# A change to a kernel

A Trainium2 kernel in raw Bass. Each change is traced through the code before it is run; then its result is given, and at the end why.

## The inputs

From the reference program:

~~~python
D_MODEL = 1024
BATCH = 1
SEQ = 512
DEPTH = 2
CHUNK = 64
HEAD_DIM = 64
A_HEADS = 8
A_LEFT_CHUNKS = 8
A_BAND = (A_LEFT_CHUNKS + 1) * CHUNK
REL_CLIP = 128
A_WIDTH = A_HEADS * HEAD_DIM
B_HEADS = 8
B_KV_HEADS = 2
B_WINDOW = 128
B_LEFT_CHUNKS = B_WINDOW // CHUNK - 1
B_BAND = (B_LEFT_CHUNKS + 1) * CHUNK
B_WIDTH = B_HEADS * HEAD_DIM
B_KV_WIDTH = B_KV_HEADS * HEAD_DIM
N_BRANCHES = 2
IN_COLS = 3 * A_WIDTH + B_WIDTH + 2 * B_KV_WIDTH + N_BRANCHES * D_MODEL
D_FF = 2816
N_EXPERTS = 8
TOP_K = 2
D_FF_EXPERT = 1408
N_DENSE = (DEPTH + 1) // 2
N_MOE = DEPTH // 2
EPS = 1e-6
NEG_INF = -1e30
kernel_name = "hybrid_chunk_relpos_swa_sink_moe"
_drawn_inputs = setup_inputs
def setup_inputs(seed: int = 0) -> dict:
    key = jax.random.key(seed)
    ks = jax.random.split(key, 20)
    def nrm(k, shape, scale):
        return jax.random.normal(k, shape, jnp.float32) * scale
    return {
        "x": nrm(ks[0], (BATCH, SEQ, D_MODEL), 1.0),
        "norm_mix": 1.0 + nrm(ks[1], (DEPTH, D_MODEL), 0.05),
        "w_in": nrm(ks[2], (DEPTH, D_MODEL, IN_COLS), D_MODEL ** -0.5),
        "b_gate": nrm(ks[3], (DEPTH, N_BRANCHES * D_MODEL), 0.1),
        "rel_bias": nrm(ks[4], (DEPTH, A_HEADS, 2 * REL_CLIP + 1), 0.1),
        "sinks": nrm(ks[5], (DEPTH, B_HEADS), 0.5),
        "w_branch_a": nrm(ks[6], (DEPTH, A_WIDTH, D_MODEL), A_WIDTH ** -0.5),
        "w_branch_b": nrm(ks[7], (DEPTH, B_WIDTH, D_MODEL), B_WIDTH ** -0.5),
        "w_out": nrm(ks[8], (DEPTH, D_MODEL, D_MODEL), D_MODEL ** -0.5),
        "norm_ffn": 1.0 + nrm(ks[9], (DEPTH, D_MODEL), 0.05),
        "ffn_w_gate": nrm(ks[10], (N_DENSE, D_MODEL, D_FF), D_MODEL ** -0.5),
        "ffn_w_up": nrm(ks[11], (N_DENSE, D_MODEL, D_FF), D_MODEL ** -0.5),
        "ffn_w_down": nrm(ks[12], (N_DENSE, D_FF, D_MODEL), D_FF ** -0.5),
        "w_router": nrm(ks[13], (N_MOE, D_MODEL, N_EXPERTS), D_MODEL ** -0.5),
        "moe_w_gate": nrm(ks[14], (N_MOE, N_EXPERTS, D_MODEL, D_FF_EXPERT), D_MODEL ** -0.5),
        "moe_w_up": nrm(ks[15], (N_MOE, N_EXPERTS, D_MODEL, D_FF_EXPERT), D_MODEL ** -0.5),
        "moe_w_down": nrm(ks[16], (N_MOE, N_EXPERTS, D_FF_EXPERT, D_MODEL), D_FF_EXPERT ** -0.5),
        "norm_final": 1.0 + nrm(ks[17], (D_MODEL,), 0.05),
    }
def setup_inputs(seed=0):
    import zlib
    import numpy as np
    out = dict(_drawn_inputs(seed))
    spreads = {}
    factors = {'b_gate': 3.989, 'rel_bias': 2.921, 'sinks': 3.804}
    for name, (base, spread) in spreads.items():
        noise = np.random.default_rng([zlib.crc32(name.encode()), seed]).standard_normal(out[name].shape)
        drawn = base * np.exp(spread * noise) if base else spread * noise
        out[name] = __import__('jax').numpy.asarray(drawn.astype(out[name].dtype))
    for name, factor in factors.items():
        out[name] = (out[name] * factor).astype(out[name].dtype)
    return out
~~~

## The kernel

This version passes the check below. Parts that the changes do not touch are left out, as marked.

~~~python
from contextlib import ExitStack
import concourse.bass as bass
from concourse import mybir
F32 = mybir.dt.float32
F32R = mybir.dt.float32r
BF16 = mybir.dt.bfloat16
U32 = mybir.dt.uint32
I32 = mybir.dt.int32
ALU = mybir.AluOpType
ACT = mybir.ActivationFunctionType
AX = mybir.AxisListType
P = 128
D = 1024
T = 512
DEPTH = 2
KD = D // P
# ... lines 17 to 19 left out
D_FF = 2816
KF = D_FF // P
# ... lines 22 to 26 left out
UNIT = 8 * P
RAW = 4
SPL = 2
# ... lines 30 to 34 left out
N_MIX = U_OUT + N_OUT
N_GU = 2 * KF
DOWN_TILES = (8, 8, 6)
N_DOWN = 3 * KD
N_FFN = N_GU + N_DOWN
# ... lines 40 to 48 stand in the diff
EXPERTS = 8
D_FFE = 1408
KFE = D_FFE // P
CHUNKS = (4, 4, 3)
N_DOWN_E = KFE + 1
M_RAW, M_SPL = 12, 6
M_UNITS = 8 * len(CHUNKS) + N_DOWN_E
M_EARLY = 7
SLOTS = 2
TAIL = 32
HALF = P // 2
CAP = P + TAIL
# ... lines 61 to 64 left out
def build_kernel(nc, xT, g_mix, w_in, b_gate, rel_ext, sinks, w_a, w_b, w_out, g_ffn, w_gu, w_down, w_router,
                 moe_gu, moe_down, g_ffn_row, g_final_row, out):
    ctx = ExitStack()
    with ctx:
        def sb(name, shape, dt=F32, where=ctx):
            return where.enter_context(nc.sbuf_tensor(name, shape, dt))
# ... lines 71 to 82 left out
        rms_inv = sb("rms_inv", [P, T])
        dense = ExitStack()
        xs = sb("xs", [P, KD, T], F32, dense)
        h_hi = sb("h_hi", [P, KD, T], F32R, dense)
        h_lo = sb("h_lo", [P, KD, T], F32R, dense)
        raw = sb("raw", [P, RAW, UNIT], F32, dense)
        w_hi = sb("w_hi", [P, SPL, UNIT], F32R, dense)
        w_lo = sb("w_lo", [P, SPL, UNIT], F32R, dense)
# ... lines 91 to 122 left out
        a_both = sb("a_both", [P, KF, 2, T], F32R, ffn)
        a_hi, a_lo = a_both[:, :, 0, :], a_both[:, :, 1, :]
        t_low = sb("t_low", [P, 9, 2, HALF_T], F32R, ffn)
        ffn.close()
# ... lines 127 to 134 stand in the diff
            return full[:, 6 + k, 0, :]
        def h_block(half, tokens):
# ... lines 137 to 151 left out
        before = sb("before", [P, P], BF16, routed)
# ... lines 153 to 168 left out
        expert = ExitStack()
        m_raw_last = sb("m_raw_last", [P, UNIT], F32, expert)
        m_hi_last = sb("m_hi_last", [P, UNIT], F32R, expert)
# ... lines 172 to 178 stand in the diff
        at_hi = sb("at_hi", [P, KFE, P], F32R, expert)
        at_lo = sb("at_lo", [P, KFE, P], F32R, expert)
        sb("expert_pad", [P, D - P], F32, expert)
        y_stage = sb("y_stage", [P, SLOTS, D], F32, expert)
# ... lines 183 to 193 left out
        def hi_of(u):
            return m_hi[:, u % M_SPL, :] if u % M_SPL < M_SPL - 1 else m_hi_last[:]
        def lo_part(u):
            return m_lo[:, u % M_SPL, :] if u % M_SPL < M_SPL - 1 else m_lo_last[:]
# ... lines 198 to 203 left out
        ps = ctx.enter_context(nc.psum_tensor("ps", [P, 8, T], F32))
        S_BANK, T_BANK, O_BANK, SUM_BANK = 2, 4, 6, 7
        SQ_BANK, IDLE_BANK = 2, 6
        UNIT_BANKS, LOGIT_BANK = (0, 1, 4, 5), 6
        raw_full = [sem(f"raw_full{i}") for i in range(RAW)]
        hi_ready, lo_ready = sem("hi_ready"), sem("lo_ready")
        unit_done = sem("unit_done")
# ... lines 211 to 219 left out
        gate_scaled, ffn_scaled = sem("gate_scaled"), sem("ffn_scaled")
# ... lines 221 to 228 left out
        silu_ready, act_ready, a_hi_ready, a_lo_ready = sem("silu_ready"), sem("act_ready"), sem("a_hi_ready"), sem("a_lo_ready")
        seven_hi, seven_lo, seven_done, sums_ready = sem("seven_hi"), sem("seven_lo"), sem("seven_done"), sem("sums_ready")
        t_full_ready, t_hi_ready, t_lo_ready = sem("t_full_ready"), sem("t_hi_ready"), sem("t_lo_ready")
        p1_kept, seven_sums, seven_lo_pool = sem("p1_kept"), sem("seven_sums"), sem("seven_lo_pool")
# ... lines 233 to 249 left out
        tail_clear, tail_moved, tail_summed, tail_up = sem("tail_clear"), sem("tail_moved"), sem("tail_summed"), sem("tail_up")
# ... lines 251 to 258 left out
        mixed, mix_step, sq_ready, root_ready, inv_ready, scaled, act_out, dve_out = sem("mixed"), sem("mix_step"), sem("sq_ready"), sem("root_ready"), sem("inv_ready"), sem("scaled"), sem("act_out"), sem("dve_out")
# ... lines 260 to 269 left out
        UNITS = list(expert_units())
# ... lines 271 to 274 left out
        GATE_BANKS, UP_BANKS = (0, 0, 0), (4, 4, 3)
# ... lines 276 to 307 left out
        OUT_PIECES = ((0, 0, D), (1, 0, D), (2, 0, D), (3, 0, T), (3, T, D))
        MORE_SEC = (ROUNDS - 1) * EXPERTS
        SCALED_EARLY = 3
        ALONE = 3
# ... lines 312 to 318 stand in the diff
            return at_both[:, c0:c1, 0:TAIL], at_both[:, c0:c1, HALF:HALF + TAIL]
        def used_columns(of, sl):
            return of if sl == 0 else of[:, :, 0:TAIL]
# ... lines 322 to 330 left out
        def own_blocks(s):
            st = step(s)
            nb, q = st["nk"] // P, s % 2
# ... lines 334 to 352 left out
        def unit_bank(u):
            return UNIT_BANKS[u % 4] if u < N_PROJ else u % 2
        def branch_banks(i):
# ... lines 356 to 384 stand in the diff
                kk, c0 = k + (0 if j == 0 else 4), HALF_T if j == 6 else 0
                return h_hi[:, kk, c0:c0 + HALF_T], h_lo[:, kk, c0:c0 + HALF_T]
            t = {1: 0, 2: 1, 3: 2, 5: 3}[j]
            hi, lo = t_split(t, k // 2)
            return hi[:, k % 2, :], lo[:, k % 2, :]
        def silu_of(f):
            return full[:, f, 0, :]
        def act_of(f):
            return full[:, f, 1, :]
# ... lines 394 to 400 stand in the diff
                          (1, 2), (1, 3), (1, 4), (1, 5), (1, 6), (1, 7))
        def halves(u):
            own, other = (slice(0, HD), slice(HD, P)), (slice(HD, P), slice(0, HD))
            if 4 <= u < 12:
                return [(own[g], q_both[:, 2 * (u - 4) + g, :], None, other[g]) for g in range(2)]
            hi, lo = (k_hi[:, 2 * u:2 * u + 2, :], k_lo[:, 2 * u:2 * u + 2, :]) if u < 4 else (kb_hi, kb_lo)
# ... lines 407 to 409 left out
            return q_both[:, hh // 2 * 2, :], q_both[:, hh // 2 * 2 + 1, :]
        block = ctx.enter_context(nc.Block())
# ... lines 412 to 422 stand in the diff
                src = moe_down if what == "down" else moe_gu[c]
                row = j if what == "down" else 4 * (what == "up") + j
                c0 = c if what == "down" else 0
                sp.dma_start(raw_of(u)[:, 0:cols], src[bass.ds(e, 1), row, :, c0:c0 + cols].rearrange("e p c -> p (e c)")
                             ).then_inc(m_full[u % M_RAW], 16)
            def load_x(k):
                sp.dma_start(xs[:, k, :], xT[:, k, :]).then_inc(x_in[k], 16)
            sp.dma_start(gains[:, 0:DEPTH, :], g_mix).then_inc(gains_in, 16)
# ... lines 431 to 438 left out
            sp.dma_start(bg[:], b_gate).then_inc(small_in, 16)
# ... lines 440 to 525 left out
        def _(pool):
# ... lines 527 to 553 left out
            def gate_lo(layer, g, half):
                n = MIX_START[layer] + U_GATE + g + 2
                c0, c1 = half * UNIT // 2, (half + 1) * UNIT // 2
                hi, lo = split_of(n, c0, c1)
# ... lines 558 to 592 left out
            def head_lo(layer, hh):
                H = layer * 2 * HEADS + hh
                r = step(4 * hh)["rows"]
                y_hi, y_lo = y_tiles(hh)
                pool.tensor_tensor(y_lo[r:r + HD, :], y_sum[r:r + HD, :], y_hi[r:r + HD, :].bitcast(F32),
# ... lines 598 to 629 stand in the diff
                double_keys(layer)
                bias_rows(layer * HEADS + 1)
# ... lines 632 to 650 left out
                if layer == 0:
                    pool.wait_ge(h32_ready, KD)
                    pool.wait_ge(t_full_ready, 2)
                    pool.tensor_tensor(t_full(2), h_block(0, second_half), h_block(0, first_half), ALU.subtract).then_inc(t_full_ready, 1)
# ... lines 655 to 671 stand in the diff
                ins.then_inc(pool_step, 1)
                pool.wait_ge(pool_step, steps[0])
# ... lines 674 to 765 left out
        def _(act_):
            A = act_
            def split_hi(n, cols=UNIT):
                A.wait_ge(raw_full[n % RAW], 16 * (n // RAW + 1))
                if n >= SPL:
                    A.wait_ge(unit_done, n - SPL + 1)
                A.activation(split_of(n, 0, cols)[0], raw[:, n % RAW, 0:cols], ACT.Copy).then_inc(hi_ready, 1)
# ... lines 773 to 829 left out
            for layer in range(DEPTH):
# ... lines 831 to 914 left out
                last = n0 + N_MIX
                warm_root()
                for u in range(N_OUT):
                    n = n0 + U_OUT + u
                    A.wait_ge(unit_done, n + 1)
                    if layer == DEPTH - 1 and n + 2 == last:
                        A.wait_ge(raw_full[last % RAW], 16 * (last // RAW + 1))
                        A.wait_ge(unit_done, last - SPL + 1)
                        A.activation(router_parts()[0], router_raw, ACT.Copy).then_inc(hi_ready, 1)
# ... lines 924 to 933 left out
                    if layer == DEPTH - 1:
                        for k in H32_AT[u]:
                            if k >= 2 and k % 2 == 0:
                                A.wait_ge(lo_ready, n0 + U_OUT + 5 + (k - 2) // 2 + 1)
# ... lines 938 to 944 stand in the diff
                            for k2 in range(2):
                                A.activation(t_split(t, k2)[0], t_pair(t, k2), ACT.Copy).then_inc(t_hi_ready, 1)
                    def silu(f):
                        A.wait_ge(ffn_scaled, f + 1)
                        A.activation(silu_of(f), silu_of(f), ACT.Silu).then_inc(silu_ready, 1)
# ... lines 950 to 998 stand in the diff
                        if (u + 2) % 3 == 2 and u + 2 < N_DOWN:
                            split_hi(n + 2, DOWN_TILES[2] * P)
                        else:
                            split_hi(n + 2)
# ... lines 1003 to 1011 left out
            A.wait_ge(unit_done, U_ROUTER + 1)
            A.activation(logits_T, ps[0:2 * EXPERTS, LOGIT_BANK, :], ACT.Copy).then_inc(logits_ready, 1)
# ... lines 1014 to 1021 left out
            expert_hi(16, M_SPL - 1)
# ... lines 1023 to 1035 stand in the diff
                                     ACT.Copy).then_inc(last_hi, 1)
                A.activation(warm[:], eps[:], ACT.Silu)
                for u in range(M_UNITS):
# ... lines 1039 to 1050 left out
                    for c in range(len(CHUNKS)):
                        nb, w = CHUNKS[c], CHUNKS[c] * P
# ... lines 1053 to 1064 left out
                    if u in TURNED_AT:
                        c = TURNED_AT[u]
                        nb = CHUNKS[c]
# ... lines 1068 to 1129 left out
        def _(V):
            def split_lo(n, cols=UNIT):
                V.wait_ge(hi_ready, n + 1)
                hi, lo = split_of(n, 0, cols)
                V.tensor_tensor(lo, raw[:, n % RAW, 0:cols], hi.bitcast(F32), ALU.subtract).then_inc(lo_ready, 1)
# ... lines 1135 to 1139 left out
            def lo_of(out, full, hi):
                return V.tensor_tensor(out, full, hi.bitcast(F32), ALU.subtract)
# ... lines 1142 to 1161 left out
            def scaled(out, bank):
                return V.tensor_tensor(out, ps[:, bank, :], rms_inv[:], ALU.mult)
# ... lines 1164 to 1182 left out
            for layer in range(DEPTH):
# ... lines 1184 to 1331 left out
                last = n0 + N_MIX
                for u in range(N_OUT):
                    n = n0 + U_OUT + u
                    V.wait_ge(unit_done, n + 1)
                    V.tensor_tensor(xs[:, u, :], xs[:, u, :], ps[:, T_BANK + n % 2, :], ALU.add).then_inc(x_updated, 1)
                    if layer == DEPTH - 1 and n + 2 == last:
                        V.wait_ge(hi_ready, last + 1)
                        V.tensor_tensor(router_parts()[1], router_raw, router_parts()[0].bitcast(F32), ALU.subtract).then_inc(lo_ready, 1)
# ... lines 1340 to 1346 left out
                        h_split_lo((norm_i + 1) * KD + u)
                    if layer == DEPTH - 1 and 2 <= u < 1 + M_SPL:
# ... lines 1349 to 1355 stand in the diff
                            for k2 in range(2):
                                V.wait_ge(t_hi_ready, 2 * t + k2 + 1)
                                hi, lo = t_split(t, k2)
                                lo_of(lo, t_pair(t, k2), hi).then_inc(t_lo_ready, 1)
                    def act_lo(f):
                        V.wait_ge(a_hi_ready, f + 1)
                        lo_of(a_lo[:, f, :], act_of(f), a_hi[:, f, :]).then_inc(a_lo_ready, 1)
# ... lines 1363 to 1425 stand in the diff
                            split_lo(n + 2, DOWN_TILES[2] * P)
                        else:
                            split_lo(n + 2)
                        if u % 3 == 2:
                            m = u // 3
                            V.wait_ge(unit_done, n + 1)
                            scaled(ps[:, m % 2, :], m % 2).then_inc(ffn_scaled, 1)
                            V.wait_ge(ffn_scaled, KF + m + 1)
# ... lines 1434 to 1526 left out
            V.tensor_tensor(r1[:, 10, :], first_[:, :, LAST], r1[:, 4, :], ALU.mult)
            link(V.tensor_tensor(r1[:, 11, :], second[:, :, LAST], r1[:, 5, :], ALU.mult))
            V.tensor_tensor(last_gate[:], r1[:, 10, :], r1[:, 11, :], ALU.add)
# ... lines 1530 to 1536 stand in the diff
            for sl in range(SLOTS):
                for t in range(TT):
                    hit_ins = V.tensor_scalar(last_hit[:, sl, t, :], numbers[:], last_row[:, sl, t:t + 1], None, ALU.is_equal)
            hit_ins.then_inc(last_rows_ready, 1)
            def mix(t, c, base):
# ... lines 1542 to 1544 left out
                V.scalar_tensor_tensor(out=x_rows[:, t, :], in0=y_of(t, c), scalar=r1[:, 4 + c, t:t + 1],
                                       in1=x_rows[:, t, :], op0=ALU.mult, op1=ALU.add).then_inc(premixed, 1)
            def section(i, first, slots, last=False):
                moves0 = T_MOVES * first
                for u in range(M_UNITS):
                    for c in range(len(CHUNKS)):
                        nb, w = CHUNKS[c], CHUNKS[c] * P
                        if u == CHUNK_END[c]["gate"] and slots > 1:
                            V.wait_ge(tail_moved, i * T_MOVES + (moves0 + 2 * c + 1))
# ... lines 1554 to 1575 left out
                    if u in TURNED_AT:
                        c = TURNED_AT[u]
                        nb = CHUNKS[c]
# ... lines 1579 to 1670 left out
        def _(E):
# ... lines 1672 to 1711 left out
            def x_unit(n, bank):
                unit_ready(n)
                for k in range(KD):
                    mm = h_part(n, bank, k)
                mm.then_inc(unit_done, 1)
# ... lines 1717 to 1750 left out
            for layer in range(DEPTH):
# ... lines 1752 to 1861 left out
                for j, (which, i) in enumerate(BRANCHES):
# ... lines 1863 to 1874 left out
                    mm.then_inc(unit_done, 1)
                def out_tiles(u, k0, k1):
# ... lines 1877 to 1882 left out
                    if k1 == KD:
                        mm.then_inc(unit_done, 1)
# ... lines 1885 to 1889 left out
                for u in range(2, N_OUT):
                    E.wait_ge(x_updated, 2 * layer * KD + u - 1)
# ... lines 1892 to 1905 stand in the diff
                        if j == 4:
# ... lines 1907 to 1927 stand in the diff
                        unit_ready(n)
                        if part == 0 and m >= 2:
                            E.wait_ge(x_updated, KD + m - 1)
                        for t in range(DOWN_TILES[part]):
                            f = 8 * part + t
                            if m == 0:
                                E.wait_ge(a_lo_ready, f + 1)
                            mm = tile_products(n, t, m % 2, a_hi[:, f, :], a_lo[:, f, :], f == 0, f == KF - 1)
                        mm.then_inc(unit_done, 1)
            E.sem_inc(at_turned, SLOTS)
            unit_ready(U_ROUTER)
            E.wait_ge(lo_ready, U_ROUTER + 1)
# ... lines 1940 to 1986 left out
            def one_pass(i, first, slots, turn_next=True, opening=False):
                def products(out, hi, lo, both, sl, x, u, lo_col, n, start, stop):
                    wh, wl = hi_of(u)[:, lo_col:lo_col + n], lo_part(u)[:, lo_col:lo_col + n]
                    if sl:
                        E.matmul(out, both[:, x, :], wh, start=start, stop=False)
                        return E.matmul(out, both[:, x, :], wl, start=False, stop=stop)
                    E.matmul(out, hi[:, x, :], wh, start=start, stop=False)
                    E.matmul(out, hi[:, x, :], wl, start=False, stop=False)
                    return E.matmul(out, lo[:, x, :], wh, start=False, stop=stop)
# ... lines 1996 to 2001 left out
                def token_products(u):
# ... lines 2003 to 2009 stand in the diff
                    what, c, j, cols = UNITS[u]
                    bank = (GATE_BANKS if what == "gate" else UP_BANKS)[c]
# ... lines 2012 to 2020 stand in the diff
                    if slots == 1:
# ... lines 2022 to 2129 left out
    A, Bw = 512, 512
    w_in = np.asarray(i["w_in"])
    o = np.cumsum([0, 512, 512, 512, 512, 128, 128, 2048])
    cols = lambda a, n: np.arange(a, a + n)
# ... lines 2134 to 2179 left out
~~~

## The check

Each version is built for the chip and then run in the instruction-level simulator with its race detector on. The run must end, and the outputs must be finite and agree with the reference within bounds. A version can fail by a data race, a semaphore race, a deadlock, NaN or inf, wrong values, a read of memory that it has not written, or a refusal by the build. The simulator fills memory that was never written with NaN and refuses most reads of bytes that still belong to an earlier tile. The race detector takes semaphore waits and drains, with what follows from them, as order. Queue order serves between TensorE's matmuls and transposes, except in the row-tile case below; on another engine it does not order a compute instruction's write after an earlier compute instruction's read, whatever the distance. It also counts as data races, when nothing orders them, two engines on one PSUM bank and 32-partition quadrant, reads included; two matmuls from different row tiles of one tiling mode into one bank and quadrant; and two Pool instructions in which different Q7 cores both read or both write the same 16 partitions, the cores being counted from each operand's start partition. A wait on an engine's compute instruction covers its earlier compute instructions. Most reads of SBUF or PSUM bytes last written under another tensor's name are refused, padding included.

## Change 1, to the kernel above

~~~diff
--- before.py
+++ after.py
@@ -40,9 +40,8 @@
 MIX_START = (0, N_MIX + N_FFN)
 FFN_START = N_MIX
 STEPS = 2 * HEADS * TT
-PLAIN = 2
-N_SEVEN = 7 * (KF - PLAIN)
-SEVEN0, SEVEN_END = FFN_START + 2 * PLAIN, FFN_START + N_GU
+PLAIN = 3
+FFN_END = FFN_START + N_GU
 HALF_T = T // 2
 PT_BLOCKS = 10
 U_ROUTER = MIX_START[1] + N_MIX
@@ -127,8 +126,7 @@
         sums = (norm, y_other, y_sum)
         def t_split(t, k2):
             if t == 3:
-                pair = slice(2 * k2, 2 * k2 + 2)
-                return h_hi[:, pair, HALF_T:T], h_lo[:, pair, HALF_T:T]
+                return [a_both[:, KF - 2 + part, k2, :].rearrange("p (b c) -> p b c", c=HALF_T) for part in range(2)]
             at = [4 * t + 2 * part + k2 for part in range(2)]
             return [t_low[:, i, :, :] if i < 9 else t_top[:, i - 9, :, :] for i in at]
         def h_full(k):
@@ -172,7 +170,7 @@
         m_lo_last = sb("m_lo_last", [P, UNIT], F32R, expert)
         y_last_lo = sb("y_last_lo", [P, D], F32R, expert)
         xg = sb("xg", [P, SLOTS, D], F32, expert)
-        xt = sb("xt", [P, KD, 2, 2 * P], F32R, expert)
+        xt = sb("xt", [P, KD, 4 * P], F32R, expert)
         m_silu = sb("m_silu", [P, CHUNKS[0], CAP], F32, expert)
         m_act = sb("m_act", [P, CHUNKS[0], CAP], F32, expert)
         m_other = sb("m_other", [P, 2, CHUNKS[0], CAP], F32, expert)
@@ -312,7 +310,11 @@
         TURN_BANKS, FIRST_TURN_BANKS = (0, 2), (0, 4)
         T_MOVES = 2 * len(CHUNKS) + 1
         def slot_columns(sl):
-            return slice(0, P) if sl == 0 else slice(P, CAP)
+            return slice(TAIL, CAP) if sl == 0 else slice(0, TAIL)
+        def x_part(part, sl):
+            if sl == 0:
+                return slice(P + part * P, 2 * P + part * P)
+            return slice(3 * P, 3 * P + TAIL) if part else slice(P - TAIL, P)
         def at_parts(sl, c0, c1):
             if sl == 0:
                 return at_hi[:, c0:c1, :], at_lo[:, c0:c1, :]
@@ -356,29 +358,47 @@
             return (2, 4) if i % 2 == 0 else (0, 6)
         def term(m, which):
             return (probs[:, which, :], (y_sum, y_other)[which][:])[m % 2] if m % 2 == 0 else (y_sum, y_other)[which][:]
-        def seven_of(i):
-            return PLAIN + i // 7, i // 7, i % 7
-        def seven_weights(i):
-            f, q, j = seven_of(i)
+        SEVENS = [f for f in range(PLAIN, KF - 2) if (f - PLAIN) % 3 < 2]
+        JOBS = [job for f in range(KF) for job in
+                ([("seven", f, j) for j in range(7)] if f in SEVENS else [("unit", f, j) for j in range(2)])]
+        JOB = {job: x for x, job in enumerate(JOBS)}
+        def job_slots():
+            at = 0
+            for kind, f, j in JOBS:
+                yield at
+                at += 2 if kind == "unit" else 1
+        SLOT = list(job_slots())
+        def frees(x):
+            last = SLOT[x] + (1 if JOBS[x][0] == "unit" else 0)
+            return max(y for y in range(x) if SLOT[y] <= last - 4)
+        FREED_BY = {d: [x for x in range(2, len(JOBS)) if frees(x) == d] for d in range(len(JOBS))}
+        def on_pool(x):
+            return JOBS[x][0] == "seven" and JOBS[x][2] == 5
+        LOW_COUNT = [sum(not on_pool(y) for y in range(2, x + 1)) for x in range(len(JOBS))]
+        def low_by(f):
+            return LOW_COUNT[JOB[("seven", f, 6)] if f in SEVENS else JOB[("unit", f, 1)]]
+        def seven_weights(f, j):
             gate, up = FFN_START + 2 * f, FFN_START + 2 * f + 1
             low, high = slice(0, T), slice(T, UNIT)
             return ((gate, low), (None, 1), (None, 2), (None, 0), (gate, high), (up, high), (None, 2))[j]
-        def seven_full(i):
-            n, part = seven_weights(i)
+        SUM_STEP = (0, 2, 3, 1, 0, 0, 4)
+        def job_full(x):
+            kind, f, j = JOBS[x]
+            n, part = (FFN_START + 2 * f + j, slice(0, UNIT)) if kind == "unit" else seven_weights(f, j)
             return sums[part][:] if n is None else raw[:, n % RAW, part]
-        SUM_STEP = (0, 2, 3, 1, 0, 0, 4)
-        def seven_split(i):
-            b, c0 = i % 4 // 2, i % 2 * T
-            return w_hi[:, b, c0:c0 + T], w_lo[:, b, c0:c0 + T]
+        def job_split(x):
+            b, c0 = SLOT[x] % 4 // 2, SLOT[x] % 2 * T
+            cols = UNIT if JOBS[x][0] == "unit" else T
+            return w_hi[:, b, c0:c0 + cols], w_lo[:, b, c0:c0 + cols]
         SEVEN_AT = (0, 2, 6, 4, 1, 3, 7)
         def seven_banks(f):
-            return ps[:, 4 * (f % 2):4 * (f % 2) + 4, :].rearrange("p b (h c) -> p (b h) c", c=HALF_T)
-        def seven_low_seen(i):
-            return 6 * (i // 7) + (1, 2, 3, 4, 5, 5, 6)[i % 7]
+            b = 4 * (SEVENS.index(f) % 2)
+            return ps[:, b:b + 4, :].rearrange("p b (h c) -> p (b h) c", c=HALF_T)
+        def pair_banks(f):
+            return {0: (0, 1), 1: (4, 5), KF - 1: (4, 5)}.get(f, (0, 2))
         def twice(half):
             return half.unsqueeze(1).to_broadcast([P, 2, HALF_T])
-        def seven_bank(i):
-            f, q, j = seven_of(i)
+        def seven_bank(f, j):
             return seven_banks(f)[:, SEVEN_AT[j], :]
         def seven_tokens(j, k):
             if j in (0, 4, 6):
@@ -394,7 +414,7 @@
         first_half, second_half = slice(0, HALF_T), slice(HALF_T, T)
         quarters = full[:].rearrange("p f i (h c) -> p (f i h) c", c=HALF_T)
         def u3_at(f):
-            return 4 * f + 6 if f + 1 < KF else 4 * f + 3
+            return 4 * f + 6 if f + 1 < KF - 2 else 4 * f + 3
         BRANCHES = ((0, 0), (0, 1), (1, 0), (1, 1), (0, 2), (1, 2), (0, 3), (1, 3))
         GATES_AT = {4 * g: g for g in range(N_GATE)}
         FIRST_PRODUCTS = ((0, 0), (0, 1), (1, 0), (1, 1), (0, 2), (0, 3), (0, 4), (0, 5), (0, 6), (0, 7),
@@ -412,11 +432,16 @@
         @block.sync
         def _(sp):
             def load(n, src):
-                if SEVEN0 <= n - RAW < SEVEN_END:
-                    sp.wait_ge(seven_lo, 6 * ((n - RAW - SEVEN0) // 2 + 1))
-                    sp.wait_ge(seven_lo_pool, (n - RAW - SEVEN0) // 2 + 1)
+                m = n - RAW
+                if FFN_START + 2 <= m < FFN_END:
+                    f, j = (m - FFN_START) // 2, m % 2
+                    if f in SEVENS:
+                        sp.wait_ge(seven_lo, low_by(f))
+                        sp.wait_ge(seven_lo_pool, SEVENS.index(f) + 1)
+                    else:
+                        sp.wait_ge(seven_lo, LOW_COUNT[JOB[("unit", f, j)]])
                 elif n >= RAW:
-                    sp.wait_ge(lo_ready, n - RAW + 1)
+                    sp.wait_ge(lo_ready, m + 1)
                 sp.dma_start(raw[:, n % RAW, 0:src.shape[1]], src).then_inc(raw_full[n % RAW], 16)
             def expert_unit(e, u):
                 what, c, j, cols = UNITS[u % M_UNITS]
@@ -598,32 +623,31 @@
                                    ALU.subtract).then_inc(y_lo_ready, 1)
                 pool.wait_ge(y_lo_ready, H + 1)
             def weight_sums(q, part):
-                n = SEVEN0 + 2 * q
+                f = SEVENS[q]
+                n = FFN_START + 2 * f
                 gate, up = raw[:, n % RAW, :], raw[:, (n + 1) % RAW, :]
+                split = lambda p, j: LOW_COUNT[JOB[("seven", SEVENS[p], j)]]
                 if part == 0:
                     pool.wait_ge(raw_full[n % RAW], 16 * (n // RAW + 1))
                     pool.wait_ge(raw_full[(n + 1) % RAW], 16 * ((n + 1) // RAW + 1))
                     if q:
-                        pool.wait_ge(seven_lo, 6 * (q - 1) + 4)
+                        pool.wait_ge(seven_lo, split(q - 1, 3))
                     pool.tensor_tensor(sums[0][:], up[:, 0:T], up[:, T:UNIT], ALU.add).then_inc(sums_ready, 1)
                     pool.wait_ge(sums_ready, 4 * q + 1)
                     pool.tensor_tensor(sums[1][:], sums[0][:], gate[:, 0:T], ALU.subtract).then_inc(sums_ready, 1)
                 if part == 1:
                     if q:
-                        pool.wait_ge(seven_lo, 6 * q)
+                        pool.wait_ge(seven_lo, split(q - 1, 6))
                     pool.tensor_tensor(sums[2][:], gate[:, 0:T], up[:, 0:T], ALU.subtract).then_inc(sums_ready, 1)
                 if part == 2:
                     pool.wait_ge(sums_ready, 4 * q + 2)
-                    pool.wait_ge(seven_lo, 6 * q + 3)
+                    pool.wait_ge(seven_lo, split(q, 2))
                     pool.tensor_tensor(sums[2][:], gate[:, T:UNIT], sums[1][:], ALU.subtract).then_inc(sums_ready, 1)
             def low_on_pool(q):
-                i = 7 * q + 5
-                pool.wait_ge(seven_hi, i + 1)
-                hi, lo = seven_split(i)
-                pool.tensor_tensor(lo, seven_full(i), hi.bitcast(F32), ALU.subtract).then_inc(seven_lo_pool, 1)
-            def act_lo_on_pool(f):
-                pool.wait_ge(a_hi_ready, f + 1)
-                pool.tensor_tensor(a_lo[:, f, :], act_of(f), a_hi[:, f, :].bitcast(F32), ALU.subtract).then_inc(a_lo_ready, 1)
+                x = JOB[("seven", SEVENS[q], 5)]
+                pool.wait_ge(seven_hi, x - 1)
+                hi, lo = job_split(x)
+                pool.tensor_tensor(lo, job_full(x), hi.bitcast(F32), ALU.subtract).then_inc(seven_lo_pool, 1)
             for layer in range(DEPTH):
                 bias_rows(layer * HEADS)
                 bias_mask(layer * HEADS)
@@ -655,17 +679,16 @@
                     pool.tensor_tensor(t_full(3), h_block(1, first_half), t_full(0), ALU.subtract).then_inc(t_full_ready, 1)
                     for part in range(3):
                         weight_sums(0, part)
-                    for q in range(1, KF - PLAIN + 1):
-                        if q < KF - PLAIN:
+                    for q in range(1, len(SEVENS)):
+                        if q % 2:
                             weight_sums(q, 0)
-                        low_on_pool(q - 1)
-                        if q < KF - PLAIN:
-                            weight_sums(q, 1)
-                        if q > 1:
-                            act_lo_on_pool(PLAIN + q - 2)
-                        if q < KF - PLAIN:
-                            weight_sums(q, 2)
-                    act_lo_on_pool(KF - 1)
+                            low_on_pool(q - 1)
+                        else:
+                            low_on_pool(q - 1)
+                            weight_sums(q, 0)
+                        weight_sums(q, 1)
+                        weight_sums(q, 2)
+                    low_on_pool(len(SEVENS) - 1)
             steps = [0]
             def one(ins):
                 steps[0] += 1
@@ -938,7 +961,6 @@
                             A.activation(h32(k), xs[:, k, :], ACT.Copy, scale=gains[:, gain_of(norm_i + 1), k:k + 1]).then_inc(h32_ready, 1)
                 if layer == 0:
                     root(norm_i + 1)
-                    split_hi(FFN_START + 2)
                     def token_parts_hi(ts):
                         for t in ts:
                             A.wait_ge(t_full_ready, (2, 1, 3, 4)[t])
@@ -950,49 +972,44 @@
                     def act_hi(f):
                         A.wait_ge(act_ready, f + 1)
                         A.activation(a_hi[:, f, :], act_of(f), ACT.Copy).then_inc(a_hi_ready, 1)
-                    def seven_high(i):
-                        n, part = seven_weights(i)
+                    def job_high(x):
+                        kind, f, j = JOBS[x]
+                        n = FFN_START + 2 * f + j if kind == "unit" else seven_weights(f, j)[0]
                         if n is None:
-                            A.wait_ge(sums_ready, 4 * (i // 7) + SUM_STEP[i % 7])
+                            A.wait_ge(sums_ready, 4 * SEVENS.index(f) + SUM_STEP[j])
                         else:
                             A.wait_ge(raw_full[n % RAW], 16 * (n // RAW + 1))
-                        A.activation(seven_split(i)[0], seven_full(i), ACT.Copy).then_inc(seven_hi, 1)
+                        A.activation(job_split(x)[0], job_full(x), ACT.Copy).then_inc(seven_hi, 1)
+                    def first_down(n):
+                        A.wait_ge(raw_full[n % RAW], 16 * (n // RAW + 1))
+                        A.activation(w_hi[:, n % SPL, :], raw[:, n % RAW, :], ACT.Copy).then_inc(hi_ready, 1)
                     for k in range(KD):
                         A.activation(h_full(k), xs[:, k, :], ACT.Copy, scale=gains[:, gain_of(1), k:k + 1]).then_inc(h32_ready, 1)
-                    for u in range(2 * PLAIN):
-                        n, f = FFN_START + u, u // 2
-                        A.wait_ge(unit_done, n + 1)
-                        if u == 1:
-                            split_hi(n + 2)
-                        if u >= 2:
-                            seven_high(2 * u - 4)
-                            seven_high(2 * u - 3)
-                        if u % 2 == 0:
+                    for x, (kind, f, j) in enumerate(JOBS):
+                        if x < 2:
+                            A.wait_ge(unit_done, FFN_START + x + 1)
+                        else:
+                            A.wait_ge(seven_done, x - 1)
+                        if kind == "seven" and j == 0:
+                            A.activation(quarters[:, 4 * f, :], seven_bank(f, 0), ACT.Copy).then_inc(p1_kept, 1)
+                        for y in FREED_BY[x]:
+                            job_high(y)
+                        if x >= len(JOBS) - 2:
+                            first_down(FFN_END + x - len(JOBS) + 2)
+                        if kind == "seven" and j == 6 and f + 1 not in SEVENS:
+                            silu(f - 1)
                             silu(f)
-                        else:
+                            act_hi(f - 1)
                             act_hi(f)
-                        if u:
-                            token_parts_hi(((0, 1), (2,), (3,))[u - 1])
-                    for i in range(N_SEVEN):
-                        f, q, j = seven_of(i)
-                        A.wait_ge(seven_done, i + 1)
-                        if j == 0:
-                            A.activation(quarters[:, 4 * f, :], seven_bank(i), ACT.Copy).then_inc(p1_kept, 1)
-                        if i + 4 < N_SEVEN:
-                            seven_high(i + 4)
-                        elif i % 2:
-                            n = SEVEN_END + (i + 4 - N_SEVEN) // 2
-                            A.wait_ge(raw_full[n % RAW], 16 * (n // RAW + 1))
-                            A.activation(w_hi[:, n % SPL, :], raw[:, n % RAW, :], ACT.Copy).then_inc(hi_ready, 1)
-                        if j == 0 and q:
-                            silu(f - 1)
-                        if j == 3 and q:
-                            act_hi(f - 1)
-                        if j == 5:
+                        if kind == "unit" and j == 0:
+                            silu(f)
+                        if kind == "unit" and j == 1:
+                            act_hi(f)
+                        if f in (1, 2):
+                            token_parts_hi((2 * f + j - 2,))
+                        if f and j == 0:
                             A.sem_inc(hi_ready, 2)
-                    silu(KF - 1)
                     warm_root()
-                    act_hi(KF - 1)
                     for u in range(N_DOWN):
                         n = FFN_START + N_GU + u
                         A.wait_ge(unit_done, n + 1)
@@ -1023,13 +1040,14 @@
             def turned_x(done, sl, banks=TURN_BANKS):
                 for hb in range(2):
                     A.wait_ge(xt_turned, done + (2 * sl + hb + 1))
-                    A.activation(xt[:, 4 * hb:4 * hb + 4, 0, slot_columns(sl)],
+                    A.activation(xt[:, 4 * hb:4 * hb + 4, x_part(0, sl)],
                                  used_columns(ps[:, banks[sl] + hb, :].rearrange("p (k c) -> p k c", c=P), sl), ACT.Copy).then_inc(xt_hi_ready, 1)
             turned_x(0, 0, FIRST_TURN_BANKS)
             turned_x(0, 1, FIRST_TURN_BANKS)
             def section(i, first, slots, last=False):
                 def low_columns(which, bank, nb):
-                    A.activation(m_other[:, which, 0:nb, :], ps[:, bank:bank + nb, CAP:2 * CAP], ACT.Copy).then_inc(tail_moved, 1)
+                    A.activation(m_other[:, which, 0:nb, 0:TAIL], ps[:, bank:bank + nb, CAP + P:2 * CAP], ACT.Copy)
+                    A.activation(m_other[:, which, 0:nb, TAIL:CAP], ps[:, bank:bank + nb, CAP:CAP + P], ACT.Copy).then_inc(tail_moved, 1)
                 def last_high(sl):
                     for half in range(2):
                         A.activation(last_parts[sl][0][:, half * T:(half + 1) * T], ps[:, Y_BANKS[sl] + half, :],
@@ -1349,7 +1367,6 @@
                         expert_lo(0, u - 2)
                 rms(norm_i + 1)
                 if layer == 0:
-                    split_lo(FFN_START + 2)
                     V.wait_ge(rms_ready, norm_i + 2)
                     def token_parts_lo(ts):
                         for t in ts:
@@ -1363,63 +1380,65 @@
                     def gated_up(f, up):
                         V.wait_ge(silu_ready, f + 1)
                         V.tensor_tensor(act_of(f), silu_of(f), up, ALU.mult).then_inc(act_ready, 1)
-                    def seven_low(i):
-                        V.wait_ge(seven_hi, i + 1)
-                        hi, lo = seven_split(i)
-                        lo_of(lo, seven_full(i), hi).then_inc(seven_lo, 1)
-                    for u in range(2 * PLAIN):
-                        n, f = FFN_START + u, u // 2
-                        V.wait_ge(unit_done, n + 1)
-                        if u % 2 == 0:
-                            scaled(silu_of(f), UNIT_BANKS[u]).then_inc(ffn_scaled, 1)
-                        if u == 0:
+                    def job_low(x):
+                        V.wait_ge(seven_hi, x - 1)
+                        hi, lo = job_split(x)
+                        lo_of(lo, job_full(x), hi).then_inc(seven_lo, 1)
+                    def gate_scaled_in_place(f):
+                        V.tensor_tensor(silu_of(f), silu_of(f), rms_inv[:], ALU.mult).then_inc(ffn_scaled, 1)
+                    for x, (kind, f, j) in enumerate(JOBS):
+                        if x < 2:
+                            V.wait_ge(unit_done, FFN_START + x + 1)
+                        else:
+                            V.wait_ge(seven_done, x - 1)
+                        if kind == "unit" and j == 0:
+                            scaled(silu_of(f), pair_banks(f)[0]).then_inc(ffn_scaled, 1)
+                        if x == 0:
                             V.wait_ge(h32_ready, KD)
                             V.tensor_tensor(t_full(1), h_block(1, second_half), h_block(0, second_half), ALU.subtract).then_inc(t_full_ready, 1)
                             V.wait_ge(t_full_ready, 1)
                             V.tensor_tensor(t_full(0), t_full(1), h_block(0, first_half), ALU.add).then_inc(t_full_ready, 1)
-                        if u == 1:
-                            split_lo(n + 2)
-                        if u >= 2:
-                            seven_low(2 * u - 4)
-                            seven_low(2 * u - 3)
-                        if u % 2:
-                            gated_up(f, ps[:, UNIT_BANKS[u], :])
-                            act_lo(f)
-                        if u:
-                            token_parts_lo(((0, 1), (2,), (3,))[u - 1])
-                    for i in range(N_SEVEN):
-                        f, q, j = seven_of(i)
-                        V.wait_ge(seven_done, i + 1)
-                        banks = seven_banks(f)
-                        if j == 1:
+                        if kind == "seven":
+                            q, banks = SEVENS.index(f), seven_banks(f)
+                        if kind == "seven" and j == 1:
                             V.wait_ge(p1_kept, q + 1)
-                            V.tensor_tensor(quarters[:, 4 * f + 2, :], quarters[:, 4 * f, :], seven_bank(i), ALU.add).then_inc(seven_sums, 1)
-                        if j == 3:
+                            if q % 2:
+                                V.wait_ge(seven_sums, 4 * q)
+                            V.tensor_tensor(quarters[:, 4 * f + 2, :], quarters[:, 4 * f, :], banks[:, 2, :], ALU.add).then_inc(seven_sums, 1)
+                        if kind == "seven" and j == 3:
                             V.wait_ge(seven_sums, 4 * q + 1)
                             V.tensor_tensor(quarters[:, 4 * f + 1:u3_at(f) + 1:u3_at(f) - 4 * f - 1, :], twice(quarters[:, 4 * f + 2, :]),
                                             banks[:, 4:7:2, :], ALU.add).then_inc(seven_sums, 1)
-                        if j == 5:
+                        if kind == "seven" and j == 5:
                             V.wait_ge(seven_sums, 4 * q + 2)
                             u3 = quarters[:, u3_at(f), :]
-                            if f + 1 < KF:
+                            if f + 1 < KF - 2:
                                 V.tensor_tensor(quarters[:, 4 * f + 2:4 * f + 4, :], twice(u3), banks[:, 3:5, :], ALU.add).then_inc(seven_sums, 1)
                             else:
                                 V.tensor_tensor(quarters[:, 4 * f + 2, :], u3, banks[:, 3, :], ALU.add)
                                 V.tensor_tensor(u3, u3, banks[:, 4, :], ALU.add).then_inc(seven_sums, 1)
-                        if j == 6:
+                        if kind == "seven" and j == 6:
                             V.tensor_tensor(quarters[:, 4 * f:4 * f + 2, :], quarters[:, 4 * f:4 * f + 2, :], banks[:, 1:8:6, :], ALU.add).then_inc(seven_sums, 1)
-                        if i + 4 < N_SEVEN and j != 1:
-                            seven_low(i + 4)
-                        elif i + 4 >= N_SEVEN and i % 2:
-                            split_lo(SEVEN_END + (i + 4 - N_SEVEN) // 2)
-                        if j == 6:
-                            V.wait_ge(seven_sums, 4 * q + 4)
-                            V.tensor_tensor(silu_of(f), silu_of(f), rms_inv[:], ALU.mult).then_inc(ffn_scaled, 1)
-                        if j == 2 and q:
+                        for y in FREED_BY[x]:
+                            if not on_pool(y):
+                                job_low(y)
+                        if x >= len(JOBS) - 2:
+                            split_lo(FFN_END + x - len(JOBS) + 2)
+                        if kind == "seven" and j == 6 and f + 1 not in SEVENS:
+                            V.wait_ge(seven_sums, 4 * (q + 1))
+                            gate_scaled_in_place(f - 1)
+                            gate_scaled_in_place(f)
                             gated_up(f - 1, act_of(f - 1))
-                        if j == 4:
+                            gated_up(f, act_of(f))
+                            act_lo(f - 1)
+                            act_lo(f)
+                        if kind == "unit" and j == 1:
+                            gated_up(f, ps[:, pair_banks(f)[1], :])
+                            act_lo(f)
+                        if f in (1, 2):
+                            token_parts_lo((2 * f + j - 2,))
+                        if f and j == 0:
                             V.sem_inc(lo_ready, 2)
-                    gated_up(KF - 1, act_of(KF - 1))
                     for u in range(N_DOWN):
                         n = FFN_START + N_GU + u
                         if (u + 2) % 3 == 2 and u + 2 < N_DOWN:
@@ -1530,7 +1549,7 @@
             def turned_x(done, sl, banks=TURN_BANKS):
                 for hb in range(2):
                     V.wait_ge(xt_hi_ready, done + (2 * sl + hb + 1))
-                    hi, lo = (xt[:, 4 * hb:4 * hb + 4, part, slot_columns(sl)] for part in range(2))
+                    hi, lo = (xt[:, 4 * hb:4 * hb + 4, x_part(part, sl)] for part in range(2))
                     lo_of(lo, used_columns(ps[:, banks[sl] + hb, :].rearrange("p (k c) -> p k c", c=P), sl), hi).then_inc(xt_lo_ready, 1)
             turned_x(0, 0, FIRST_TURN_BANKS)
             turned_x(0, 1, FIRST_TURN_BANKS)
@@ -1892,14 +1911,33 @@
                     out_tiles(u, 0, KD)
                 if layer == 0:
                     first_units(FFN_START, 1, UNIT_BANKS, KD)
-                    for u in range(2, 2 * PLAIN):
-                        x_unit(FFN_START + u, UNIT_BANKS[u])
-                    for i in range(N_SEVEN):
-                        f, q, j = seven_of(i)
-                        E.wait_ge(seven_hi, i + 1)
-                        if j == 0 and q < 2:
-                            E.wait_ge(act_ready, q + 1)
-                        if j == 0 and q >= 2:
+                    def whole_unit(x, f, j):
+                        if f == 2 or (f > 2 and j == 0):
+                            E.wait_ge(ffn_scaled, 1)
+                        if f > 2:
+                            E.wait_ge(seven_sums, 4 * len([g for g in SEVENS if g <= (f - 2)]))
+                        bank = pair_banks(f)[j]
+                        wh, wl = job_split(x)
+                        E.wait_ge(seven_hi, x - 1)
+                        for k in range(KD):
+                            at = slice(k * P, (k + 1) * P)
+                            E.matmul(ps[:, bank, :], wh[:, at], h_hi[:, k, :], start=k == 0, stop=False)
+                            E.matmul(ps[:, bank, :], wh[:, at], h_lo[:, k, :], start=False, stop=False)
+                            if k == 0:
+                                E.wait_ge(seven_lo, LOW_COUNT[x])
+                            mm = E.matmul(ps[:, bank, :], wl[:, at], h_hi[:, k, :], start=False, stop=k == KD - 1)
+                        mm.then_inc(seven_done, 1)
+                    def block_product(x, f, j):
+                        q, out = SEVENS.index(f), seven_bank(f, j)
+                        if j == 0 and q % 2 == 0:
+                            E.wait_ge(ffn_scaled, f)
+                        if j == 1 and q == 0:
+                            E.wait_ge(act_ready, 1)
+                        if j == 3 and q % 2 == 0:
+                            E.wait_ge(act_ready, f)
+                        if j == 0 and q == 1:
+                            E.wait_ge(act_ready, 2)
+                        if j == 0 and q % 2 and q > 1:
                             E.wait_ge(seven_sums, 4 * (q - 1))
                         if q == 0 and j in (1, 2, 3, 5):
                             E.wait_ge(t_lo_ready, (2, 4, 6, 0, 8)[j - 1])
@@ -1907,21 +1945,26 @@
                             E.wait_ge(p1_kept, q + 1)
                         if j in (5, 6):
                             E.wait_ge(seven_sums, 4 * q + j - 4)
+                        wh, wl = job_split(x)
+                        E.wait_ge(seven_hi, x - 1)
                         for k in range(4):
-                            wh, wl = (part[:, k * P:(k + 1) * P] for part in seven_split(i))
+                            at = slice(k * P, (k + 1) * P)
                             hi, lo = seven_tokens(j, k)
-                            E.matmul(seven_bank(i), wh, hi, start=k == 0, stop=False)
-                            E.matmul(seven_bank(i), wh, lo, start=False, stop=False)
-                            if k == 0:
-                                if j == 5:
-                                    E.wait_ge(seven_lo_pool, q + 1)
-                                else:
-                                    E.wait_ge(seven_lo, seven_low_seen(i))
-                            mm = E.matmul(seven_bank(i), wl, hi, start=False, stop=k == 3)
+                            E.matmul(out, wh[:, at], hi, start=k == 0, stop=False)
+                            E.matmul(out, wh[:, at], lo, start=False, stop=False)
+                            if k == 0 and on_pool(x):
+                                E.wait_ge(seven_lo_pool, q + 1)
+                            elif k == 0:
+                                E.wait_ge(seven_lo, LOW_COUNT[x])
+                            mm = E.matmul(out, wl[:, at], hi, start=False, stop=k == 3)
                         mm.then_inc(seven_done, 1)
-                        if j == 6:
+                    for x, (kind, f, j) in enumerate(JOBS):
+                        if x < 2:
+                            continue
+                        (whole_unit if kind == "unit" else block_product)(x, f, j)
+                        if f and j == (1 if kind == "unit" else 6):
                             E.sem_inc(unit_done, 2)
-                    E.wait_ge(seven_sums, 4 * (KF - PLAIN - 1))
+                    E.wait_ge(ffn_scaled, KF - 1)
                     for u in range(N_DOWN):
                         n = FFN_START + N_GU + u
                         m, part = u // 3, u % 3
@@ -2003,7 +2046,7 @@
                     what, c, j, cols = UNITS[u]
                     w = cols // 2
                     for k in (2 * j, 2 * j + 1):
-                        mm = products(ps[:, 0 if what == "gate" else 2, 0:w], xt[:, :, 0, 0:P], xt[:, :, 1, 0:P], None, 0, k,
+                        mm = products(ps[:, 0 if what == "gate" else 2, 0:w], xt[:, :, x_part(0, 0)], xt[:, :, x_part(1, 0)], None, 0, k,
                                       u, (k % 2) * w, w, k == 0, k == KD - 1)
                     return mm
                 def feature_products(u):
@@ -2012,9 +2055,9 @@
                     for k in (2 * j, 2 * j + 1):
                         for b in range(CHUNKS[c]):
                             at = (k % 2) * (cols // 2) + b * P
-                            E.matmul(ps[:, bank + b, 0:2 * CAP].rearrange("p (i c) -> p i c", i=2), hi_of(u)[:, at:at + P], xt[:, k, :, 0:CAP],
+                            E.matmul(ps[:, bank + b, 0:2 * CAP], hi_of(u)[:, at:at + P], xt[:, k, P - TAIL:3 * P + TAIL],
                                      start=k == 0, stop=False)
-                            mm = E.matmul(ps[:, bank + b, 0:CAP], lo_part(u)[:, at:at + P], xt[:, k, 0, 0:CAP], start=False, stop=k == KD - 1)
+                            mm = E.matmul(ps[:, bank + b, 0:CAP], lo_part(u)[:, at:at + P], xt[:, k, P - TAIL:2 * P], start=False, stop=k == KD - 1)
                     return mm
                 if opening:
                     turn_rows(0, 16, FIRST_TURN_BANKS)
~~~

### Trace

1. Hunks in order.
 - Constants: `PLAIN = 3`, `FFN_END`.
 - `t_split(3)`: `h_hi/h_lo` to `a_both` rows 20, 21.
 - `xt` becomes `[P, KD, 4 * P]`; `slot_columns`, `x_part`.
 - Job tables: `SEVENS`, `JOBS`, `SLOT`, `frees`, `LOW_COUNT`, `job_split`, `pair_banks`; `u3_at` bound.
 - `load`: waits on `seven_lo`, `seven_lo_pool`.
 - Pool: `weight_sums` thresholds, loop order, `act_lo_on_pool` removed.
 - ScalarE and VectorE: job loops; early split of unit 2 removed.
 - Expert: `turned_x`, `low_columns`.
 - TensorE: `whole_unit`, `block_product`, new end wait; expert matmul slices.

2. Tables. KF = 22, so `SEVENS` = 3,4,6,7,9,10,12,13,15,16,18,19 (12). Whole features are 0,1,2,5,8,11,14,17,20,21. JOBS = 20 + 84 = 104; slots = 40 + 84 = 124. A pair of sevens takes 14 slots, so each unit starts on an even slot and `job_split`'s UNIT-wide slice stays in one buffer.

3. Is a weight slot reused too early? x=2: last slot 5, `frees` wants slot <= 1, giving job 0. x=6 is slot 12, freed by job 4 (slots 8,9). x=10, slot 16, is freed by job 6, slot 12. x=103 ends at 123, freed by 101 (slot 118, ending 119). `frees` never decreases, so `job_high` runs in job order, and `seven_hi >= x - 1` names job x. ScalarE waits `seven_done, x - 1` before overwriting. VectorE waits that and `seven_hi`; Pool inherits it from `seven_hi`. Closed.

4. Tail of the jobs. x=102 (slot 120, half 0) frees `FFN_END`'s half; the old code put `FFN_START + 4` in half 0 too, so FFN_START is even and parity agrees. `first_down` precedes the final `A.sem_inc(hi_ready, 2)`, while `split_lo(FFN_END)` waits FFN_END+1. Does that lock? ScalarE reaches the increment after `silu(21)`, whose `ffn_scaled` 22 VectorE issues at the top of x=102, before `split_lo`. Increments total 2 + 21*2 = 44, plus one. FFN_END+1 needs all of them, so no stray increment substitutes. `unit_done` totals likewise.

5. Raw loads. Unit f is released by `LOW_COUNT[JOB[("unit", f, j)]]`, a VectorE subtract that waited for the ScalarE read. A seven is released by its j=6 low plus the Pool low of j=5. Pool's raw reads in `weight_sums` end with part 2, whose result j=6 consumes. Every reader is covered.

6. Pool deadlock? q=1 (f=4): `weight_sums(1, 0)` precedes `low_on_pool(0)`, and f=4's raw waits for f=2, a whole unit. q=2 (f=6): its raw waits for f=4, needing `seven_lo_pool` 2, and there `low_on_pool(1)` comes first. q=3 (f=7) waits for unit 5. The parity test matches. `sums[1]` rewritten after Pool's own read: `sums_ready, 4 * q + 1` stands between and covers it. `sums[2]` waits the previous j=6 low, then the j=2 low.

7. PSUM banks.
 - f=1 uses 4,5. f=2 uses 0,2: bank 0 is read by `scaled(0)`, waited as `ffn_scaled` 1; the squares' use of bank 2 precedes this job's ScalarE split.
 - f=3 uses 0..3: j0 waits `ffn_scaled` 3 (feature 2's gate), j1 (bank 1) waits `act_ready` 1, j3 (bank 2) waits `act_ready` 3.
 - f=4 uses 4..7 and waits `act_ready` 2 for feature 1.
 - Unit 5 waits `seven_sums` 4; f=6 waits `ffn_scaled` 6, then `act_ready` 6; f=7 (q=3) waits `seven_sums` 8.
 - Unit 20 waits 44; unit 21 on banks 4,5 waits 48. Down bank 0 waits `ffn_scaled` 21, feature 20's read.
 The scales are issued in feature order, so these counts name the right instruction. Inside a seven, bank 1 (j5) waits `4q+1` and bank 3 (j6) waits `4q+2`.

8. Activation quarters. f=3 borrows quarter 18, in feature 4's act; at f=4 j1 `V.wait_ge(seven_sums, 4 * q)` gives 4, after the read. f=4 borrows quarter 22 in feature 5; `gated_up(5)` comes after `seven_sums` 8. For f=19, `u3_at` gives 79, slice 77:80:2, two quarters. At j=6 of the second seven VectorE waits 4(q+1), scales both, and ScalarE's `silu`, `act_hi` answer in the same order. No cycle.

9. `t_split(3)`: rows 20 and 21 are written at x=5, read by j=5 of the sevens (last f=19), and first overwritten by `act_hi(20)` after unit 20's `seven_done`. `act_lo(20)` follows `a_hi_ready`. The view is `[P, 2, 256]` and `hi[:, k % 2, :]` fits. `h_hi` now stays whole, as units 5..21 need. `t_lo_ready` 2,4,6,8 come at x=2..5, before j=1,2,3,5 need them.

10. Could unit 2's early writes to `full[:, 2]` strike a live `t_full`? At x=4 VectorE writes it without a `t_full_ready` 4 wait, while Pool may still read `t_full(0)` for `t_full(3)`. The placement of `t_full` is left out. `h_full` takes rows 6..13, index 0; eight half-pairs would exactly fill rows 14..21, but rows 2..5 would also hold them. This stays open.

11. Expert layout. Columns of `xt`: tail hi 96..128, main hi 128..256, main lo 256..384, tail lo 384..416. The moving slice 96:416 is 320 = 2 * CAP columns, within one bank by the Trainium skill's 512-column limit on a matmul output. Every byte of it is written by `turned_x` for both slots. PSUM columns 0..160 hold tail then main, matching `slot_columns`; 160..288 main lo, 288..320 tail lo. `low_columns` copies the latter to `0:TAIL` and the former to `TAIL:CAP`, so sums align; its increment rides the second copy and covers the first. The `lo_part` product uses 96:256, the same order. Single-slot sections read `x_part(0, 0)` and `x_part(1, 0)`. Other consumers of these columns are left out apart from `slot_columns`, kept as the interface.

12. Arithmetic: a unit sums wh·hi + wh·lo + wl·hi over 8 k; its `rms_inv` scale is applied to the gate as before. `act_lo` for all f now runs on VectorE in order, so `a_lo_ready` counts hold.

13. No fault follows from the printed lines. The riskiest visible access is unit 20's bank 0 and 2 reuse after seven 18, closed by `E.wait_ge(seven_sums, 4 * len(...))`, 44 there. The residual risk is `t_full`'s place (a race) and unseen tail-column users. The forecast is a pass.

Verdict before the run: it passes the check (chance of passing: 76 in 100).

### Result

The version passed the check. It also gave the right result on a Trainium2 chip.

## Why change 1 passed

A near version failed with a semaphore race:

~~~text
SemaphoreRace: PE (I-12822) increments semaphore 106:unit_done from 52 to 54 and is not ordered after Activation (I-3842)'s wait for it >= 52, which can be met by PE (I-12795) (incremented it to 52) and also by this update: on hardware the wait may pass after either.
~~~

From that version to this one:

~~~diff
--- before.py
+++ after.py
@@ -1963,5 +1963,5 @@
                             continue
                         (whole_unit if kind == "unit" else block_product)(x, f, j)
-                        if f and j == 0:
+                        if f and j == (1 if kind == "unit" else 6):
                             E.sem_inc(unit_done, 2)
                     E.wait_ge(ffn_scaled, KF - 1)
~~~

The easiest place to break is `unit_done`. The first two jobs are waited with `unit_done, FFN_START + x + 1`; afterwards TensorE adds 2 by `E.sem_inc(unit_done, 2)`, with no wait in that line.

The near version did so after job 2 (`f` = 1, `j` = 0). Job 2 waits `seven_hi` 1, which ScalarE supplies at its own trip x = 0, since `frees(2)` is 0. ScalarE's wait at x = 1 comes later, and neither `seven_hi` 1 nor `seven_lo` 1 follows from the increment to 52, so the increase from 52 to 54 could meet that wait. The message names Activation's wait for 52, I-12795 (to 52) and I-12822 (to 54). That wait is the x = 1 one: the additions of 2 start from FFN_START + 2, and of ScalarE's two waits on `unit_done` in the job loop, for FFN_START + 1 and FFN_START + 2, only the second can be for a value from which 2 is added; so FFN_START, whose value is not printed, is 50.

The passing line `j == (1 if kind == "unit" else 6)` puts the increment after job 3. Slot 6 ends at 7, so `frees(3)` is 1: `job_high(3)` and `job_low(3)` run after the x = 1 waits on ScalarE and VectorE. Job 3 needs `seven_hi` 2 and `seven_lo` 2, so both waits have passed. The rule, that a wait must not be meetable by a later increment that is ordered neither after the wait nor after the increments it counts, fits the message. The given result is also right on the chip; no run of the near version on a chip is shown.

The trace in hindsight. The forecast was right. The recounts hold: 104 jobs, 124 slots, `seven_sums` 44 before unit 20 and 48 before unit 21, moving slice of 320 columns.

No step reached the place that decided the near version. Step 4 closes with "`unit_done` totals likewise", which compares totals and never asks whether the x = 1 waits are over when the increment of 2 issues.

Step 10 rested on the left-out placement of `t_full`, and its row filling was a guess; step 11 left unseen users of the tail columns. The result shows neither led to a reported failure.

To carry over. When a change moves a bulk `sem_inc` that stands in for skipped units, find the last real wait on that semaphore and show that the increment's engine already depends on something issued after that wait on each waiting engine, or on the increments that the wait counts; matching totals do not show it.
